# A change to a kernel

A Trainium2 kernel in Tile for eight cores. Each change is traced through the code before it is run; then its result is given, and at the end why.

## The inputs

From the reference program:

~~~python
D_MODEL = 1024
BATCH = 1
SEQ = 1024
DEPTH = 1
MEM_LEN = 256
HEAD_DIM = 64
N_DIFF_HEADS = 4
DIFF_V_DIM = 2 * HEAD_DIM
N_FOX_HEADS = 8
N_MEM_HEADS = 4
MEM_HEAD_DIM = D_MODEL // N_MEM_HEADS
D_FF = 4 * D_MODEL
N_BUCKETS = 32
MAX_DISTANCE = 128
Q_BLOCK = 128
EPS = 1e-6
DIFF_QK_W = N_DIFF_HEADS * 2 * HEAD_DIM
DIFF_V_W = N_DIFF_HEADS * DIFF_V_DIM
FOX_W = N_FOX_HEADS * HEAD_DIM
IN_SPLITS = [DIFF_QK_W, DIFF_QK_W, DIFF_V_W, FOX_W, FOX_W, FOX_W, N_FOX_HEADS, D_MODEL, D_MODEL]
IN_COLS = int(sum(IN_SPLITS))
IN_OFFSETS = [int(v) for v in np.cumsum(IN_SPLITS)[:-1]]
kernel_name = "hybrid_diff_fox_gated_block"
_drawn_inputs = setup_float32
def setup_float32(seed: int = 0) -> dict:
    key = jax.random.key(0)
    ks = jax.random.split(key, 24)
    n = lambda k, shape, s: jax.random.normal(k, shape, jnp.float32) * s
    gain = lambda k, shape: 1.0 + 0.02 * jax.random.normal(k, shape, jnp.float32)
    L = DEPTH
    return {
        "x": n(ks[0], (BATCH, SEQ, D_MODEL), 1.0),
        "mem": n(ks[1], (BATCH, MEM_LEN, D_MODEL), 1.0),
        "w_in": n(ks[2], (L, D_MODEL, IN_COLS), D_MODEL ** -0.5),
        "b_forget": 3.0 + n(ks[3], (L, N_FOX_HEADS), 1.0),
        "lambda_q1": n(ks[4], (L, HEAD_DIM), 0.1),
        "lambda_k1": n(ks[5], (L, HEAD_DIM), 0.1),
        "lambda_q2": n(ks[6], (L, HEAD_DIM), 0.1),
        "lambda_k2": n(ks[7], (L, HEAD_DIM), 0.1),
        "g_subln": gain(ks[8], (L, DIFF_V_DIM)),
        "rel_bias": n(ks[9], (N_BUCKETS, N_DIFF_HEADS), 0.5),
        "w_diff_out": n(ks[10], (L, DIFF_V_W, D_MODEL), DIFF_V_W ** -0.5),
        "w_fox_out": n(ks[11], (L, FOX_W, D_MODEL), FOX_W ** -0.5),
        "w_o": n(ks[12], (L, D_MODEL, D_MODEL), D_MODEL ** -0.5),
        "g_mix": gain(ks[13], (L, D_MODEL)),
        "g_mem_q": gain(ks[14], (L, D_MODEL)),
        "g_mem_kv": gain(ks[15], (L, D_MODEL)),
        "w_q_mem": n(ks[16], (L, D_MODEL, D_MODEL), D_MODEL ** -0.5),
        "w_kv_mem": n(ks[17], (L, D_MODEL, 2 * D_MODEL), D_MODEL ** -0.5),
        "w_o_mem": n(ks[18], (L, D_MODEL, D_MODEL), D_MODEL ** -0.5),
        "g_mlp": gain(ks[19], (L, D_MODEL)),
        "w1": n(ks[20], (L, D_MODEL, D_FF), D_MODEL ** -0.5),
        "w2": n(ks[21], (L, D_FF, D_MODEL), D_FF ** -0.5),
        "g_final": gain(ks[22], (D_MODEL,)),
    }
def setup_float32(seed=0):
    import zlib
    import numpy as np
    out = dict(_drawn_inputs(seed))
    spreads = {}
    factors = {'lambda_k1': 4.16,
     'lambda_q2': 4.423,
     'g_subln': 6.323,
     'g_mix': 3.188,
     'g_mem_q': 8.0,
     'g_mem_kv': 8.0,
     'g_mlp': 9.74,
     'g_final': 7.952}
    for name, (base, spread) in spreads.items():
        noise = np.random.default_rng([zlib.crc32(name.encode()), seed]).standard_normal(out[name].shape)
        drawn = base * np.exp(spread * noise) if base else spread * noise
        out[name] = __import__('jax').numpy.asarray(drawn.astype(out[name].dtype))
    for name, factor in factors.items():
        out[name] = (out[name] * factor).astype(out[name].dtype)
    return out
def setup_inputs():
    return {k: jnp.asarray(v).astype(jnp.bfloat16) for k, v in setup_float32(0).items()}
~~~

## The kernel

This version passes the check below. Parts that the changes do not touch are left out, as marked.

~~~python
import math
import numpy as np
import ml_dtypes
import concourse.bass as bass
import concourse.tile as tile
from concourse import mybir
from concourse.kernels.custom_comms.operand import DstId, remote_transfer
from concourse.libnrt import PhysicalAddress, get_dma_mask_from_physical, logical_to_physical_core_id
BF = mybir.dt.bfloat16
F32 = mybir.dt.float32
R32 = mybir.dt.float32r
F16 = mybir.dt.float16
AF = mybir.ActivationFunctionType
OP = mybir.AluOpType
AX = mybir.AxisListType
P = 128
D = 1024
NB = 8
EPS = 1e-6
BIG = 1e30
LAMBDA_INIT = 0.8 - 0.6
GROUPS = [list(range(8))]
ARMS = 256
def input_shard_spec():
    return {
        "rel_bias": (None, ("core_a", "core_b")),
        "b_forget": (None, ("core_a", "core_b", "hbm")),
    }
def _bf(a):
    return np.ascontiguousarray(a.astype(ml_dtypes.bfloat16))
def _buckets(dist):
    dist = np.maximum(dist, 0)
    d = np.maximum(dist, 1).astype(np.float32)
    large = 16 + (np.log(d / np.float32(16)) / np.float32(np.log(128 / 16)) * np.float32(16)).astype(np.int32)
    large = np.minimum(large, 31)
    return np.where(dist < 16, dist, large)
# ... lines 37 to 63 left out
def kernel(tc, ins, outs):
# ... lines 65 to 70 left out
    gscr = nc.dram_tensor("gscr", [1, 384], BF, kind="Internal")
    x = ins["x"][0]
    mem = ins["mem"][0]
    w_in = ins["w_in"][0]
    const = tc.alloc_tile_pool(name="const", bufs=1)
    wpool = tc.alloc_tile_pool(name="wpool", bufs=9)
    psum = tc.alloc_tile_pool(name="psum", bufs=1, space=bass.MemoryType.PSUM)
    turn = {"n": 0, "split": False}
    def bank(cols, dt, name, scores):
        if not turn["split"]:
            scores = turn["n"] % 4 != 3
            turn["n"] += 1
        return psum.tile([P, cols], dt, tag="s" if scores else "o", bufs=6 if scores else 2, name=name)
    def ps(name, scores=False):
        return bank(512, F32, name, scores)
    def psb(name, dt=F16):
        return bank(1024, dt, name, False)
    early = tc.alloc_tile_pool(name="early", bufs=1)
    gmx = const.tile([8, P], BF, name="gmx")
    nc.scalar.dma_start(out=gmx[:], in_=ins["g_mix"][0].rearrange("(k p) -> k p", p=P))
    ohs = const.tile([33, 384], BF, name="ohs")
    nc.scalar.dma_start(out=ohs[:], in_=oh_d[:, :])
    tabs = const.tile([33, 1], BF, name="tabs")
    nc.vector.memset(tabs[:], 1.0)
    nc.scalar.dma_start(out=tabs[0:32, :], in_=ins["rel_bias"][:, :])
    idt = const.tile([P, P], BF, name="idt")
    nc.scalar.dma_start(out=idt[:], in_=cb_d[:, 0:P])
    identb = idt[:]
    xts = [early.tile([P, D], BF, tag="xt", bufs=5, name="xt") for b in range(NB)]
    def load_x(b):
        nc.sync.dma_start(out=xts[b][:], in_=x[b * P:(b + 1) * P, :])
    wb = early.tile([P, NB, 449], BF, tag="wbt", name="wb")
    def wcols(c0, c1, off):
        nc.sync.dma_start(out=wb[:, :, c0:c1], in_=w_in[:, off].rearrange("(k p) c -> p k c", p=P))
    load_x(0)
# ... lines 106 to 120 left out
    QT = early.tile([P, D], R32, name="QT")
    KT = early.tile([P, D], R32, name="KT")
    Vall = early.tile([P, NB, 3, 65], F16, name="Vall")
    zf = early.tile([P, NB], F32, name="zf")
    rx = early.tile([P, NB], F32, name="rx")
    sx = early.tile([P, NB], F32, name="sx")
    nc.vector.memset(Vall[:, :, :, 64:65], 1.0)
    rcs = early.tile([P, P], BF, name="rcs")
    nc.vector.memset(rcs[:], 0.0)
    cs = early.tile([P, P], BF, name="cs")
    nc.vector.memset(cs[:], 0.0)
    CT = early.tile([P, P], BF, name="CT")
    nmax = early.tile([P, 2, NB], F32, name="nmax")
    mpart = early.tile([P, 2, NB, 2], F32, name="mpart")
    logf = early.tile([P, NB], F32, name="logf")
    incl = early.tile([P, NB], F32, name="incl")
    ones8 = early.tile([P, NB], F32, name="ones8")
    nc.vector.memset(ones8[:], 1.0)
    osend = const.tile([P, NB, 192], F16, name="osend")
    orecv = const.tile([P, NB, 192], F16, name="orecv")
    xTs = [None, None]
    order = {}
    lo, hi = slice(0, 64), slice(64, 128)
    bfor = const.tile([P, 1], BF, name="bfor")
    nc.gpsimd.dma_start(out=bfor[:], in_=ins["b_forget"][0:1, :].broadcast_to((P, 1)))
    cb = const.tile([P, cb_np.shape[1]], BF, name="cb")
    nc.sync.dma_start(out=cb[:], in_=cb_d[:, :])
    cf = const.tile([P, 2 * P], F32, name="cf")
    nc.sync.dma_start(out=cf[:], in_=cf_d[:, :])
    gin = const.tile([25, P], BF, name="gin")
    for i, nm in enumerate(("g_mem_q", "g_mem_kv", "g_mlp")):
        nc.gpsimd.dma_start(out=gin[8 * i:8 * i + 8, :], in_=ins[nm][0].rearrange("(k p) -> k p", p=P))
    nc.gpsimd.dma_start(out=gin[24:25, :], in_=ins["g_subln"][:, :])
    lqk = const.tile([P, 4, 64], BF, name="lqk")
    for i, nm in enumerate(("lambda_q1", "lambda_k1", "lambda_q2", "lambda_k2")):
        nc.gpsimd.dma_start(out=lqk[:, i, :], in_=ins[nm][0:1, :].broadcast_to((P, 64)))
    gfin = const.tile([P, D], BF, name="gfin")
    ident = const.tile([P, P], F16, name="ident")
# ... lines 159 to 162 left out
    xown = const.tile([P, D], BF, name="xown")
    nc.sync.dma_start(out=xown[:], in_=x[bass.ds(pid * P, P), :])
    mts = []
    for b in range(2):
        mt = early.tile([P, D], BF, tag="xt", bufs=5, name="mt")
        nc.sync.dma_start(out=mt[:], in_=mem[b * P:(b + 1) * P, :])
        mts.append(mt)
    nc.sync.dma_start(out=gfin[:], in_=ins["g_final"].rearrange("(o d) -> o d", o=1).broadcast_to((P, D)))
    wkv = early.tile([P, NB, 256], BF, name="wkv")
    w_kv = ins["w_kv_mem"][0]
    nc.sync.dma_start(out=wkv[:, :, 0:128], in_=w_kv[:, bass.ds(pid * P, P)].rearrange("(k p) c -> p k c", p=P))
    nc.sync.dma_start(out=wkv[:, :, 128:256], in_=w_kv[:, bass.ds(pid * P + 1024, P)].rearrange("(k p) c -> p k c", p=P))
    def wchunk(src, r0, nk, c0, ncol, name):
        t = wpool.tile([P, nk, ncol], BF, tag="w", name=name)
        h = nk // 2
        for i in range(2):
            r = r0 + i * h * P
            d = nc.sync.dma_start(
                out=t[:, i * h:(i + 1) * h, :], in_=src[r:r + h * P, c0:c0 + ncol].rearrange("(k p) c -> p k c", p=P))
            if len(wdmas) >= 3:
                tc.add_manual_dep(
                    d.ins, wdmas[-3].ins.name, mybir.DependencyInfo(mybir.DependencyClass.Sync, mybir.DependencyReason.DATA),
                    reason="few weight loads in flight")
            wdmas.append(d)
        return t
    wdmas = []
    wg = [wchunk(w_in, 0, 8, 3080 + 512 * i, 512, "wg") for i in range(4)]
    wfox = wchunk(ins["w_fox_out"][0], 0, 4, 0, 1024, "wfox")
    wdif = wchunk(ins["w_diff_out"][0], 0, 4, 0, 1024, "wdif")
    wo = [wchunk(ins["w_o"][0], 512 * i, 4, 0, 1024, "wo") for i in range(2)]
    wq = [wchunk(ins["w_q_mem"][0], 512 * i, 4, 0, 1024, "wq") for i in range(2)]
    wom = [wchunk(ins["w_o_mem"][0], 512 * i, 4, 0, 1024, "wom") for i in range(2)]
    w1 = [wchunk(ins["w1"][0], 0, 8, 512 * i, 512, "w1") for i in range(8)]
    w2 = [wchunk(ins["w2"][0], 1024 * (i % 4), 8, 512 * (i // 4), 512, "w2") for i in range(8)]
    mm = nc.tensor.matmul
    nhalf = const.tile([P, 1], F32, name="nhalf")
    nc.gpsimd.memset(nhalf[:], -0.5)
    epst = const.tile([P, 1], F32, name="epst")
    nc.gpsimd.memset(epst[:], EPS)
    gps = psb("gps", BF)
    nc.tensor.transpose(gps[:, 0:8], gmx[:, :], identb[0:8, 0:8])
    gcm = const.tile([P, 8], F32, name="gcm")
    nc.vector.tensor_scalar(gcm[:], gps[:, 0:8], 32.0, None, op0=OP.mult)
    g_mix = gcm[:]
    wv = early.tile([P, NB, 193], F16, name="wv")
    wqk = early.tile([P, NB, 256], R32, name="wqk")
    def gain(dst, c0, c1, eng):
        eng.tensor_tensor(dst, wb[:, :, c0:c1], g_mix.unsqueeze(2).broadcast_to((P, 8, c1 - c0)), op=OP.mult)
    def after(op, dep, why):
        tc.add_manual_dep(op.ins, dep.ins.name, mybir.DependencyInfo(mybir.DependencyClass.Sync, mybir.DependencyReason.DATA), reason=why)
        return op
    def row_sumsq(src, ss):
        junk = early.tile([P, D], BF, tag="junk", bufs=1, name="junk")
        nc.scalar.activation(junk[:], src[:], AF.Square, accum_out=ss)
    def rstd_of(ss, rs, n):
        ms = early.tile([P, n], F32, tag="ms", bufs=3, name="ms")
        nc.vector.tensor_scalar(ms[:], ss, D * EPS, None, op0=OP.add)
        nc.gpsimd.tensor_tensor(rs, ms[:], nhalf[:].broadcast_to((P, n)), op=OP.pow)
    def rms_rows(src):
        ss = early.tile([P, 1], F32, tag="ss", bufs=3, name="ss")
        rs = early.tile([P, 1], F32, tag="rs", bufs=3, name="rs")
        row_sumsq(src, ss[:])
        nc.gpsimd.tensor_scalar(ss[:], ss[:], D * EPS, None, op0=OP.add)
        nc.gpsimd.tensor_tensor(rs[:], ss[:], nhalf[:], op=OP.pow)
        xn = early.tile([P, D], F16, tag="xn", bufs=3, name="xn")
        order["xn"] = nc.gpsimd.tensor_scalar(xn[:], src[:], rs[:], None, op0=OP.mult)
        return xn
    def transp8(src, name, dt=F16):
        t = psb(name, dt)
        for k in range(8):
            nc.tensor.transpose(t[:, k * P:(k + 1) * P], src[:, k * P:(k + 1) * P], identb if dt == BF else ident)
        return t
    def bcast(g):
        return g.unsqueeze(2).broadcast_to((P, 8, P))
    def split2(dst, src, shape, nm):
        nc.vector.tensor_copy(dst(0), src)
        nc.vector.tensor_tensor(dst(1), src, dst(0), op=OP.subtract)
    bf32 = early.tile([P, 1], F32, name="bf32")
    nc.vector.tensor_copy(bf32[:], bfor[:])
    def xT_block(b):
        hb = b // 4
        if b % 4 == 0:
            xTs[hb] = early.tile([P, NB, 512], R32, tag="big", bufs=2, name="xT")
        tp = transp8(xts[b], "tp", BF)
        dst = xTs[hb][:, :, (b % 4) * P:(b % 4 + 1) * P]
        src = tp[:].rearrange("p (k t) -> p k t", k=8)
        if b in (1, 4):
            nc.scalar.activation(dst, src, AF.Copy)
        else:
            nc.vector.tensor_copy(dst, src)
        row_sumsq(xts[b], sx[:, b:b + 1])
    v_acc = {}
    def v_mm(b):
        lc = slice((b % 4) * P, (b % 4 + 1) * P)
        v_acc[b] = acc = ps("v")
        n = 193 if b < 4 else 192
        for k in range(8):
            mm(acc[:, 0:n], lhsT=xTs[b // 4][:, k, lc].bitcast(BF)[:, 1::2], rhs=wv[:, k, 0:n], start=(k == 0), stop=(k == 7))
    def z_late():
        acc = ps("zl")
        for b in range(4):
            for k in range(8):
                mm(acc[:, b:b + 1], lhsT=xTs[1][:, k, b * P:(b + 1) * P].bitcast(BF)[:, 1::2], rhs=wv[:, k, 192:193], start=(k == 0), stop=(k == 7))
        zt = early.tile([P, 4], F32, name="zt")
        nc.vector.tensor_tensor(zt[:], acc[:, 0:4], rx[:, 4:8], op=OP.mult)
        nc.vector.tensor_scalar(zf[:, 4:8], zt[:], bf32[:], None, op0=OP.add)
    def v_evac(b):
        nc.scalar.activation(
            Vall[:, b, :, 0:64], v_acc[b][:, 0:192].rearrange("p (g d) -> p g d", g=3), AF.Copy, scale=rx[:, b:b + 1])
        if b < 4:
            nc.vector.tensor_scalar(zf[:, b:b + 1], v_acc[b][:, 192:193], rx[:, b:b + 1], bf32[:], op0=OP.mult, op1=OP.add)
    qk_acc = {}
    def qk_mm(hb, t):
        for w0 in ((128, 0)[t],):
            acc = ps("qk", scores=(hb == 1 and t == 1))
            qk_acc[hb, t] = acc
            for k in range(8):
                mm(acc[:], lhsT=wqk[:, k, w0:w0 + 128], rhs=xTs[hb][:, k, :], start=(k == 0), stop=(k == 7))
    rbc = early.tile([P, 2, 512], F32, name="rbc")
    def r_rows():
        split2(lambda j: rcs[:, 8 * j:8 * j + 8], rx[:], [8], "spr")
        rtp = ps("rtp")
        mm(rtp[:, 0:P], lhsT=rcs[:], rhs=identb, start=True, stop=True)
        RT = early.tile([P, P], BF, name="RT")
        order["RT"] = nc.vector.tensor_copy(RT[:], rtp[:, 0:P])
        return RT
    rbps = {}
    def r_bcast(RT, hb):
        rbps[hb] = rbp = ps("rbp")
        for b in range(4):
            mm(rbp[:, b * P:(b + 1) * P], lhsT=sel[0:64, 4 * hb + b, :], rhs=RT[0:64, :], start=True, stop=True)
        nc.scalar.activation(rbc[:, hb, :], rbp[:], AF.Copy)
    def qk_evac(hb):
        c = slice(512 * hb, 512 * hb + 512)
        for (dst, t) in ((KT, 0), (QT, 1)):
            order["qk"] = nc.vector.tensor_tensor(dst[:, c], qk_acc[hb, t][:], rbc[:, hb, :], op=OP.mult)
    def forget():
        za = early.tile([P, NB], F32, name="za")
        nc.scalar.activation(za[:], zf[:], AF.Abs)
        ze = early.tile([P, NB], F32, name="ze")
        nc.scalar.activation(ze[:], za[:], AF.Exp, scale=-1.0)
        zl = early.tile([P, NB], F32, name="zl")
        nc.scalar.activation(zl[:], ze[:], AF.Ln, bias=1.0)
        after(nc.vector.scalar_tensor_tensor(logf[:], zf[:], 0.0, zl[:], op0=OP.min, op1=OP.subtract), order["RT"], "no wait before it")
    def cumul_mm():
        cps = ps("cps")
        mm(cps[:, 0:8], lhsT=cf[:, 0:P], rhs=logf[:], start=True, stop=True)
        mm(cps[:, 8:16], lhsT=cf[:, P:2 * P], rhs=logf[:], start=True, stop=True)
        tot = early.tile([P, NB], F32, name="tot")
        after(nc.vector.tensor_copy(tot[:], cps[:, 8:16]), order["qk"], "behind the queries")
        nc.vector.tensor_tensor_scan(incl[:], ones8[:], tot[:], 0.0, op0=OP.mult, op1=OP.add)
        excl = early.tile([P, NB], F32, name="excl")
        nc.vector.tensor_tensor(excl[:], tot[:], incl[:], op=OP.subtract)
        c8 = early.tile([P, NB], F32, name="c8")
        nc.vector.tensor_tensor(c8[:], excl[:], cps[:, 0:8], op=OP.subtract)
        split2(lambda j: cs[:, 64 + 8 * j:64 + 8 * j + 8], c8[:], [8], "spc")
        c8r = early.tile([P, NB], F32, name="c8r")
        nc.vector.tensor_tensor(c8r[:], c8[:], cs[:, 64:72], op=OP.subtract)
        order["cs"] = nc.vector.tensor_tensor(cs[:, 80:88], c8r[:], cs[:, 72:80], op=OP.subtract)
    def cumul_T():
        ctp = ps("ctp")
        mm(ctp[:, 0:P], lhsT=cs[:], rhs=identb, start=True, stop=True)
        nc.scalar.activation(CT[:], ctp[:, 0:P], AF.Copy)
    sbank, ploc, tloc, slots = {}, {}, {}, {"n": 0}
    def scores(units):
        seqs, views = [], []
        for hd in "df":
            t = ps("s" + hd, scores=True)
            rows = lo if hd == "d" else hi
            ops, off = [], 0
            for i, part in units:
                qs = slice(i * P, (i + 1) * P)
                k0 = part * 512
                k1 = min((i + 1) * P, k0 + 512)
                w = k1 - k0
                o = off - k0
                ops.append((off, off + w, QT[rows, qs], KT[rows, k0:k1]))
                if hd == "d":
                    for kb, hc in ((i - 1, 128), (i, 0)):
                        if k0 <= kb * P < k1:
                            for h in range(2):
                                ops.append((o + kb * P, o + kb * P + P, hank[:, h, hc:hc + P], half[lo, h, :]))
                else:
                    if k1 == (i + 1) * P:
                        for h in range(2):
                            ops.append((off + w - P, off + w, half[hi, 2 + h, :], half[hi, h, :]))
                    for kb in range(k0 // P, k1 // P):
                        ops.append((o + kb * P, o + kb * P + P, sel[hi, kb, :], CT[hi, :]))
                views.append((i, part, hd, t[:, off:off + w]))
                sbank.setdefault((i, hd), []).append((t[:, off:off + w], k0, w))
                off += w
            seqs.append((t, ops))
        for n in range(max(len(ops) for _, ops in seqs)):
            for t, ops in seqs:
                if n < len(ops):
                    mm(t[:, ops[n][0]:ops[n][1]], lhsT=ops[n][2], rhs=ops[n][3], start=(n == 0), stop=(n == len(ops) - 1))
        for i, part, hd, v in views:
            u = "df".index(hd)
            nc.vector.tensor_reduce(mpart[:, u, i, part:part + 1], v, axis=AX.X, op=OP.max)
        if units[0][0] < 4:
            iu = slice(units[0][0], units[-1][0] + 1, 2)
            nc.vector.tensor_scalar(nmax[:, :, iu], mpart[:, :, iu, 0], -0.125, None, op0=OP.mult)
        for i, part, hd, v in views:
            u = "df".index(hd)
            if part == 1:
                nc.vector.tensor_scalar(
                    nmax[:, u, i:i + 1], mpart[:, u, i, 0:1], mpart[:, u, i, 1:2], -0.125, op0=OP.max, op1=OP.mult)
    def probs(blocks):
        if "t" not in slots:
            slots["t"] = early.tile([P, 8, D], F16, tag="big", bufs=2, name="PP")
        for i in blocks:
            for u in range(2):
                slot, off = (2 * u + i // 2, 512 * (i % 2)) if i < 4 else (2 * (i % 2) + u, 0)
                ploc[i, "df"[u]] = slots["t"][:, slot, off:off + (i + 1) * P]
        for part in range(2):
            for i in blocks:
                for u in range(2):
                    for v, k0, w in sbank[i, "df"[u]][part:part + 1]:
                        nc.scalar.activation(ploc[i, "df"[u]][:, k0:k0 + w], v, AF.Exp, scale=0.125, bias=nmax[:, u, i:i + 1])
    def probs_T(blocks, hd):
        t = psb("pT")
        slot = 4 + slots["n"] % 4
        slots["n"] += 1
        dst = slots["t"][:, slot, :]
        n = 0
        for i in blocks:
            for h in hd:
                tloc[i, h] = dst[:, n * P:(n + i + 1) * P]
                for j in range(i + 1):
                    nc.tensor.transpose(t[:, n * P:(n + 1) * P], ploc[i, h][:, j * P:(j + 1) * P], ident)
                    n += 1
        nc.vector.tensor_copy(dst[:, 0:n * P], t[:, 0:n * P])
    def pv(blocks):
        o = ps("o")
        nb = len(blocks)
        seq = []
        for n, i in enumerate(blocks):
            for j in range(i + 1):
                seq.append((195 * n, 195 * n + 130, tloc[i, "d"][:, j * P:(j + 1) * P], Vall[:, j, 0:2, :].rearrange("p a b -> p (a b)"), j == 0, j == i))
            for j in range(i + 1):
                seq.append((195 * n + 130, 195 * n + 195, tloc[i, "f"][:, j * P:(j + 1) * P], Vall[:, j, 2, :], j == 0, j == i))
        for c0, c1, l, r, a, b in seq:
            mm(o[:, c0:c1], lhsT=l, rhs=r, start=a, stop=b)
        o3 = o[:, 0:195 * nb].rearrange("p (g d) -> p g d", g=3 * nb)
        rc = early.tile([P, 6, 1], F32, tag="rc", bufs=2, name="rc")
# ... lines 408 to 411 left out
    with tc.manual_schedule(engines={mybir.EngineType.PE, mybir.EngineType.Activation}):
# ... lines 413 to 415 left out
        grow = const.tile([1, 384], BF, name="grow")
        nc.vector.tensor_copy(grow[:], vps[0:1, 0:384])
        nc.gpsimd.dma_start(out=gscr[:, :], in_=grow[:])
        hank = const.tile([64, 2, 256], BF, name="hank")
# ... lines 420 to 431 left out
        gcol = const.tile([P, 25], F32, name="gcol")
        nc.vector.tensor_copy(gcol[:], gps[:, 0:25])
        gkv32 = const.tile([P, 8], F32, name="gkv32")
# ... lines 435 to 438 left out
        lpr = const.tile([P, 2, 64], F32, name="lpr")
        nc.vector.tensor_tensor(lpr[:], lqk[:, 0::2, :], lqk[:, 1::2, :], op=OP.mult)
        lsum = const.tile([P, 2], F32, name="lsum")
        nc.vector.tensor_reduce(lsum[:], lpr[:], axis=AX.X, op=OP.add)
        lex = const.tile([P, 2], F32, name="lex")
        nc.scalar.activation(lex[:], lsum[:], AF.Exp)
        nlam = const.tile([P, 1], F32, name="nlam")
        nc.vector.scalar_tensor_tensor(nlam[:], lex[:, 1:2], -LAMBDA_INIT, lex[:, 0:1], op0=OP.add, op1=OP.subtract)
        gsub8 = const.tile([P, 1], F32, name="gsub8")
        nc.vector.tensor_scalar(gsub8[:], g_sub, (1.0 - LAMBDA_INIT) * math.sqrt(128.0), None, op0=OP.mult)
        hTo = const.tile([P, NB, P], F16, name="hTo")
        xTo = const.tile([P, NB, P], BF, name="xTo")
# ... lines 451 to 470 left out
        RT = r_rows()
# ... lines 472 to 475 left out
        junk1 = early.tile([P, 1], F32, name="junk1")
        nc.scalar.activation(junk1[:], epst[:], AF.Exp)
        qk_evac(0)
        cumul_mm()
        r_bcast(RT, 1)
        tp = transp8(xown, "tpx", BF)
        after(nc.vector.tensor_copy(xTo[:], tp[:].rearrange("p (k t) -> p k t", k=8)), order["cs"], "behind the running sums")
        v_mm(5)
        v_evac(5)
        tph = transp8(xn_own, "tpo")
        v_mm(6)
        cumul_T()
        nc.scalar.activation(hTo[:], tph[:].rearrange("p (k t) -> p k t", k=8), AF.Copy)
        hgain = nc.gpsimd.tensor_tensor(hTo[:], hTo[:], bcast(g_mix), op=OP.mult)
        v_evac(6)
        turn["split"] = True
        scores([(0, 0), (2, 0)])
        scores([(1, 0)])
        scores([(3, 0)])
        xn_mem = [rms_rows(mts[b]) for b in range(2)]
        qk_mm(1, 0)
        probs([0, 2])
        probs([1])
        probs([3])
        qk_mm(1, 1)
        qk_evac(1)
        v_mm(7)
        v_evac(7)
        sig = const.tile([P, 2, NB, P], F16, name="sig")
        def gate(n, fs=range(4), acc=None, scores=False):
            acc = acc or ps("gate", scores)
            for f in fs:
                for k in range(8):
                    mm(acc[:, f * P:(f + 1) * P], lhsT=wg[n][:, k, f * P:(f + 1) * P], rhs=hTo[:, k, :], start=(k == 0), stop=(k == 7))
            return acc
        def gate_evac(n, acc):
            gi, hf = n // 2, n % 2
            th = const.tile([P, 512], F32, tag="ge", bufs=1, name="ge")
            nc.scalar.activation(th[:], acc[:], AF.Tanh, scale=0.5)
            nc.gpsimd.tensor_scalar(
                sig[:, gi, 4 * hf:4 * hf + 4, :].rearrange("p f t -> p (f t)"), th[:], 0.5, 0.5, op0=OP.mult, op1=OP.add)
        memT = early.tile([P, NB, 256], F16, name="memT")
        wkg = early.tile([P, NB, 256], F16, tag="wbt", name="wkg")
        after(nc.gpsimd.tensor_tensor(wkg[:], wkv[:], g_kv.unsqueeze(2).broadcast_to((P, 8, 256)), op=OP.mult), order["xn"], "behind the short ones")
        probs_T([0, 1], "df")
        probs_T([2], "df")
        probs_T([3], "df")
        scores([(4, 0)])
        scores([(4, 1)])
# ... lines 525 to 528 left out
        for i in range(5, 8):
# ... lines 530 to 535 left out
            if i == 5:
                for b in range(2):
                    tp = transp8(xn_mem[b], "tpm")
                    if b:
                        nc.scalar.activation(memT[:, :, b * P:(b + 1) * P], tp[:].rearrange("p (k t) -> p k t", k=8), AF.Copy)
                    else:
                        nc.vector.tensor_copy(memT[:, :, b * P:(b + 1) * P], tp[:].rearrange("p (k t) -> p k t", k=8))
            if i == 6:
                kvmine = const.tile([P, 512], F16, name="kvmine")
                kvall = const.tile([P, 8, 512], F16, name="kvall")
                acc = ps("kacc")
                for k in range(8):
                    mm(acc[:, 0:256], lhsT=wkg[:, k, 0:128], rhs=memT[:, k, :], start=(k == 0), stop=(k == 7))
                nc.vector.tensor_copy(kvmine[:, 0:256], acc[:, 0:256])
                acc = ps("vacc")
                for b in range(2):
                    for k in range(8):
                        mm(acc[:, b * P:(b + 1) * P], lhsT=memT[:, k, b * P:(b + 1) * P], rhs=wkg[:, k, 128:256], start=(k == 0), stop=(k == 7))
                nc.vector.tensor_copy(kvmine[:, 256:512], acc[:, 0:256])
            if i == 7:
                g0 = gate(0, scores=True)
            pv([i - 1])
        for hd in "df":
            probs_T([7], hd)
        gate_evac(0, g0)
        g1 = gate(1, range(2), scores=True)
        pv([7])
        after(nc.gpsimd.tensor_scalar(gfin[:], gfin[:], 32.0, None, op0=OP.mult), order["xn"], "behind the short ones")
        turn["split"] = False
        gate(1, range(2, 4), g1)
        gate_evac(1, g1)
        g2 = gate(2)
    with tc.collective(replica_groups=GROUPS, shared_outs=[kvall[:], orecv[:]], sems=2) as cc:
        inc = cc.remote_dma_broadcast_einops(kvall[:], kvmine[:], remote_sem=cc.sems[0], repeat="R p f -> S p R f")
        inc2 = cc.remote_dma_broadcast_einops(orecv[:], osend[:], remote_sem=cc.sems[1], rearrange="R p S f -> S p R f")
        cc.wait_inc(cc.sems[1], inc2, acquire=[orecv[:]])
        cc.wait_inc(cc.sems[0], inc, acquire=[kvall[:]])
    early.release()
    late = tc.alloc_tile_pool(name="late", bufs=1, reuse_waits="tile")
    def rstd_late(dst, ss, d, n):
        ms = late.tile([P, n], F32, tag="msl", bufs=2, name="msl")
        nc.vector.tensor_scalar(ms[:], ss, d * EPS, None, op0=OP.add)
        nc.gpsimd.tensor_tensor(dst, ms[:], nhalf[:].broadcast_to((P, n)), op=OP.pow)
    ones = late.tile([P, 1], BF, name="ones")
    nc.gpsimd.memset(ones[:], 1.0)
    near = late.tile([P, 3, D], BF, name="near")
    far = late.tile([P, 4, D], BF, name="far")
    ybT = late.tile([P, 4, P], F16, name="ybT")
    yaT = late.tile([P, 4, P], F16, name="yaT")
    mT = late.tile([P, NB, P], F16, name="mT")
    def proj_T(w, rhs, name, between=None):
        banks = [ps(name), ps(name)]
        for kh in range(2):
            if kh and between:
                between()
            for hf in range(2):
                for f in range(4):
                    c = (4 * hf + f) * P
                    for k in range(4):
                        mm(banks[hf][:, f * P:(f + 1) * P], lhsT=w[kh][:, k, c:c + P], rhs=rhs[:, 4 * kh + k, :],
                           start=(kh == 0 and f == 0 and k == 0), stop=(kh == 1 and f == 3 and k == 3))
        return banks
    def resid(banks, prev, g, nm, dt):
        xT = late.tile([P, NB, P], F32, tag=nm + "x", name=nm + "x")
        xg = late.tile([P, NB, P], dt, tag="xg", name=nm + "g")
        xs = late.tile([P, NB, P], BF, tag="xs", name=nm + "s")
        for hf in range(2):
            sl = slice(4 * hf, 4 * hf + 4)
            nc.vector.tensor_tensor(xT[:, sl, :], banks[hf][:].rearrange("p (f t) -> p f t", f=4), prev[:, sl, :], op=OP.add)
            nc.vector.tensor_tensor(xg[:, sl, :], xT[:, sl, :], g[:, sl].unsqueeze(2).broadcast_to((P, 4, P)), op=OP.mult)
            nc.scalar.activation(xs[:, sl, :], xT[:, sl, :], AF.Square)
        return xT, xg, xs
    def sumsq(xs, nm):
        sp = ps(nm)
        for k in range(8):
            mm(sp[:, 0:1], lhsT=xs[:, k, :], rhs=ones[:], start=(k == 0), stop=(k == 7))
        return sp
    with tc.manual_schedule(engines={mybir.EngineType.PE, mybir.EngineType.Activation}):
        dd = late.tile([P, 4, P], F32, name="dd")
        nc.vector.scalar_tensor_tensor(dd[:], orecv[:, 1::2, 0:128], nlam[:], orecv[:, 0::2, 0:128], op0=OP.mult, op1=OP.add)
        sq = late.tile([P, 4, P], F32, name="sq")
        s4 = late.tile([P, 4], F32, name="s4")
        nc.vector.tensor_tensor(sq[:], dd[:], dd[:], op=OP.mult)
        nc.vector.tensor_reduce(s4[:], sq[:], axis=AX.X, op=OP.add)
        r4 = late.tile([P, 4], F32, name="r4")
        rstd_late(r4[:], s4[:], 128, 4)
        tp = psb("ybt")
        yb = late.tile([P, NB, 64], F16, name="yb")
        nc.scalar.activation(yb[:], orecv[:, :, 128:192], AF.Copy)
        for k in range(4):
            nc.tensor.transpose(tp[:, k * P:(k + 1) * P], yb[:, 2 * k:2 * k + 2, :].rearrange("p a b -> p (a b)"), ident)
        nc.scalar.activation(ybT[:].rearrange("p k t -> p (k t)"), tp[:, 0:512], AF.Copy)
        gate_evac(2, g2)
        gate_evac(3, gate(3))
        ya = late.tile([P, 4, P], F16, name="ya")
        nc.vector.tensor_tensor(ya[:], dd[:], r4[:].unsqueeze(2).broadcast_to((P, 4, P)), op=OP.mult)
        def branch(w, rhs, hf, name):
            acc = ps(name)
            for f in range(4):
                for k in range(4):
                    mm(acc[:, f * P:(f + 1) * P], lhsT=w[:, k, (4 * hf + f) * P:(4 * hf + f + 1) * P], rhs=rhs[:, k, :], start=(k == 0), stop=(k == 3))
            return acc
        mbs = []
        for hf in range(2):
            bps = branch(wfox, ybT, hf, "bps")
            mb = late.tile([P, 512], F32, tag="mb", bufs=2, name="mb")
            nc.vector.tensor_tensor(mb[:], bps[:], sig[:, 1, 4 * hf:4 * hf + 4, :].rearrange("p f t -> p (f t)"), op=OP.mult)
            mbs.append(mb)
        tp = psb("yat")
        for k in range(4):
            nc.tensor.transpose(tp[:, k * P:(k + 1) * P], ya[:, k, :], ident)
        nc.scalar.activation(yaT[:].rearrange("p k t -> p (k t)"), tp[:, 0:512], AF.Copy, scale=gsub8[:])
        for hf in range(2):
            aps = branch(wdif, yaT, hf, "aps")
            ma = late.tile([P, 512], F32, tag="ma", bufs=2, name="ma")
            nc.vector.tensor_tensor(ma[:], aps[:], sig[:, 0, 4 * hf:4 * hf + 4, :].rearrange("p f t -> p (f t)"), op=OP.mult)
            nc.vector.tensor_tensor(mT[:, 4 * hf:4 * hf + 4, :].rearrange("p f t -> p (f t)"), ma[:], mbs[hf][:], op=OP.add)
        x1, x1g, x1s = resid(proj_T(wo, mT, "wo_"), xTo, g_mq, "x1", F16)
        rs1 = late.tile([P, 1], F32, name="rs1")
        nrs1 = late.tile([P, 1], F32, name="nrs1")
        def norm1():
            sp = sumsq(x1s, "ss1")
            rstd_late(rs1[:], sp[:, 0:1], D, 1)
            nc.vector.tensor_scalar(rs1[:], rs1[:], 2.0, None, op0=OP.mult)
            nc.vector.tensor_scalar(nrs1[:], rs1[:], -1.0, None, op0=OP.mult)
        qbk = proj_T(wq, x1g, "q_", norm1)
        qT = late.tile([P, NB, P], F16, tag="qT", name="qT")
        pm = late.tile([P, 4, 256], F16, name="pm")
        mx4 = late.tile([P, 4], F32, name="mx4")
        nb4 = late.tile([P, 4], F32, name="nb4")
        sm4 = late.tile([P, 4], F32, name="sm4")
        rc4 = late.tile([P, 4], F32, name="rc4")
        pT = late.tile([P, 8, P], F16, name="pT")
        oT = late.tile([P, NB, P], F16, tag="mT", name="oT")
# ... lines 670 to 708 left out
        aT = late.tile([P, 32, P], BF, name="aT")
        def up(c, acc, kh):
            for f in range(4):
                for k in range(4 * kh, 4 * kh + 4):
                    mm(acc[:, f * P:(f + 1) * P], lhsT=w1[c][:, k, f * P:(f + 1) * P], rhs=x2g[:, k, :],
                       start=(kh == 0 and f == 0 and k == 0), stop=(kh == 1 and f == 3 and k == 7))
        def relu2(c, acc):
            rl = late.tile([P, 512], BF, tag="rl", bufs=2, name="rl")
            nc.scalar.activation(rl[:], acc[:], AF.Relu)
            return nc.vector.tensor_tensor(aT[:, 4 * c:4 * c + 4, :].rearrange("p f t -> p (f t)"), rl[:], rl[:], op=OP.mult)
# ... lines 719 to 724 left out
        for c in range(2, 8):
            acc = ps("u")
            up(c, acc, 0)
            up(c, acc, 1)
            last = relu2(c, acc)
            if c < 4:
                ms = nc.gpsimd.memset((near, far)[c - 2][:], 0.0)
                tc.add_manual_dep(
                    ms.ins, last.ins.name, mybir.DependencyInfo(mybir.DependencyClass.Sync, mybir.DependencyReason.DATA),
                    reason="the queue is free from here")
        sp2 = sumsq(x2s, "ss2")
        ms2 = late.tile([P, 1], F32, name="ms2")
        nc.vector.tensor_scalar(ms2[:], sp2[:, 0:1], 1.0 / D, EPS, op0=OP.mult, op1=OP.add)
        rs2 = late.tile([P, 1], F32, name="rs2")
        nc.vector.reciprocal(rs2[:], ms2[:])
        x2b = late.tile([P, NB, P], BF, tag="qT", name="x2b")
        nc.vector.tensor_copy(x2b[:], x2[:])
        tp = psb("x2r", BF)
        for k in range(8):
            nc.tensor.transpose(tp[:, k * P:(k + 1) * P], x2b[:, k, :], identb)
        x2r = late.tile([P, D], BF, tag="sq", name="x2r")
        nc.vector.tensor_copy(x2r[:], tp[:])
        sqw = late.tile([P, 1], F32, name="sqw")
        nc.scalar.activation(sqw[:], epst[:], AF.Sqrt)
        yT = late.tile([P, NB, P], BF, tag="xg", name="yT")
        y = late.tile([P, D], F32, tag="x1x", name="y")
        yg = late.tile([P, D], F32, tag="x2x", name="yg")
        groups = ((0, 4), (4, 7), (7, 8))
        ssy = late.tile([P, len(groups)], F32, name="ssy")
        sb = late.tile([P, 1], F32, name="sb")
        sy = late.tile([P, 1], F32, name="sy")
        ry = late.tile([P, 1], F32, name="ry")
        junk = late.tile([P, D], BF, tag="dd", name="junkl")
        mine = late.tile([P, D], BF, name="mine")
        for h in range(2):
            t = slice(64 * h, 64 * h + 64)
            for g, (f0, f1) in enumerate(groups):
                n = f1 - f0
                yp = ps("y")
                for k in range(32):
                    for f in range(f0, f1):
                        w = w2[4 * (f // 4) + k // 8]
                        mm(yp[:, (f - f0) * 64:(f - f0 + 1) * 64], lhsT=w[:, k % 8, f % 4 * P:(f % 4 + 1) * P], rhs=aT[:, k, t],
                           start=(k == 0 and f == f0), stop=(k == 31 and f == f1 - 1))
                nc.vector.tensor_copy(yT[:, f0:f1, t], yp[:, 0:64 * n].rearrange("p (f t) -> p f t", f=n))
                tp = psb("yt", BF)
                for f in range(f0, f1):
                    nc.tensor.transpose(tp[0:64 * h + 64, (f - f0) * P:(f - f0 + 1) * P], yT[:, f, 0:64 * h + 64], identb)
                c = slice(f0 * P, f1 * P)
                nc.vector.scalar_tensor_tensor(y[t, c], tp[t, 0:n * P], rs2[t], x2r[t, c], op0=OP.mult, op1=OP.add)
                nc.scalar.activation(junk[t, c], y[t, c], AF.Square, accum_out=ssy[t, g:g + 1])
                nc.vector.tensor_tensor(yg[t, c], y[t, c], gfin[t, c], op=OP.mult)
                if g == 1:
                    nc.vector.scalar_tensor_tensor(sb[t], ssy[t, 0:1], D * EPS, ssy[t, 1:2], op0=OP.add, op1=OP.add)
            nc.scalar.activation(sy[t], ssy[t, 2:3], AF.Sqrt, bias=sb[t])
            nc.vector.reciprocal(ry[t], sy[t])
            nc.vector.tensor_scalar(mine[t, 0:640], yg[t, 0:640], ry[t], None, op0=OP.mult)
            nc.scalar.activation(mine[t, 640:D], yg[t, 640:D], AF.Copy, scale=ry[t])
    halves = (slice(0, 64), slice(64, P))
    with tc.collective(replica_groups=GROUPS, shared_outs=[near[:], far[:]], sems=4) as cc:
        for arm in tc.SwitchCoreId([mybir.EngineType.Pool], n=ARMS):
            rank = arm.logical % 8
            src = int(arm) % 128
            dst = logical_to_physical_core_id(arm.logical % 128 - rank, arm.node_id_4, trn_type="TRN2")
            if rank:
                to = PhysicalAddress.from_phys(dst, node_id=arm.node_id_4)
                for h, t in enumerate(halves):
                    cc.remote_dma_fused([remote_transfer(
                        dst_ids=[DstId(rid=to.rid, pnc=to.pnc)],
                        dma_engine_mask=get_dma_mask_from_physical(src, dst),
                        remote_sem=cc.sems[2 * h + rank // 4].sem,
                        src=mine[t, :],
                        dst=near[t, rank - 1, :] if rank < 4 else far[t, rank - 4, :],
                    )])
            else:
                cc.wait_entry_barrier(synchronizes=[near[:], far[:]])
                n_in = [0, 0]
                for r in range(1, 8):
                    other = logical_to_physical_core_id(arm.logical % 128 + r, arm.node_id_4, trn_type="TRN2")
                    n_in[r // 4] += bin(get_dma_mask_from_physical(other, src)).count("1")
                for h, t in enumerate(halves):
                    cc.wait_inc(cc.sems[2 * h], n_in[0], acquire=[near[t]])
                    cc.wait_inc(cc.sems[2 * h + 1], n_in[1], acquire=[far[t]])
    for t in halves:
        a, b = t.start, t.stop
        rows = out[0].rearrange("(r p) f -> p r f", p=P)
        nc.sync.dma_start(out=rows[a:b, 0, :], in_=mine[t, :])
        nc.sync.dma_start(out=rows[a:b, 1:4, :], in_=near[t, :, :])
        nc.sync.dma_start(out=rows[a:b, 4:8, :], in_=far[t, :, :])
    late.release()
    psum.release()
    wpool.release()
    const.release()
~~~

## The check

Each version is built for the chip and then run in the instruction-level simulator with its race detector on. The run must end, and the outputs must be finite and agree with the reference within bounds. A version can fail by a data race, a semaphore race, a deadlock, NaN or inf, wrong values, a read of memory that it has not written, or a refusal by the build. The simulator fills memory that was never written with NaN and refuses most reads of bytes that still belong to an earlier tile. Tile gives a tile its slot at its first write; tiles of one tag take their slots in the order in which the code first writes them, while other ready work may be reordered; a deadlock over slots is found when the kernel is built.

## Change 1, to the kernel above

~~~diff
--- before.py
+++ after.py
@@ -172,28 +172,40 @@
     w_kv = ins["w_kv_mem"][0]
     nc.sync.dma_start(out=wkv[:, :, 0:128], in_=w_kv[:, bass.ds(pid * P, P)].rearrange("(k p) c -> p k c", p=P))
     nc.sync.dma_start(out=wkv[:, :, 128:256], in_=w_kv[:, bass.ds(pid * P + 1024, P)].rearrange("(k p) c -> p k c", p=P))
-    def wchunk(src, r0, nk, c0, ncol, name):
-        t = wpool.tile([P, nk, ncol], BF, tag="w", name=name)
+    wdmas = []
+    def after(op, dep, why):
+        tc.add_manual_dep(op.ins, dep.ins.name, mybir.DependencyInfo(mybir.DependencyClass.Sync, mybir.DependencyReason.DATA), reason=why)
+        return op
+    def wload(t, src, r0, nk, c0, ncol):
         h = nk // 2
         for i in range(2):
             r = r0 + i * h * P
             d = nc.sync.dma_start(
                 out=t[:, i * h:(i + 1) * h, :], in_=src[r:r + h * P, c0:c0 + ncol].rearrange("(k p) c -> p k c", p=P))
+            if len(wdmas) == 8:
+                after(d, order["p"], "the probabilities have their room")
             if len(wdmas) >= 3:
                 tc.add_manual_dep(
                     d.ins, wdmas[-3].ins.name, mybir.DependencyInfo(mybir.DependencyClass.Sync, mybir.DependencyReason.DATA),
                     reason="few weight loads in flight")
             wdmas.append(d)
         return t
-    wdmas = []
-    wg = [wchunk(w_in, 0, 8, 3080 + 512 * i, 512, "wg") for i in range(4)]
+    def wchunk(src, r0, nk, c0, ncol, name, pool=None):
+        if pool is None:
+            t = wpool.tile([P, nk, ncol], BF, tag="w", name=name)
+        else:
+            t = pool.tile([P, nk, ncol], BF, tag="wl", bufs=3, name=name)
+        return wload(t, src, r0, nk, c0, ncol)
+    wg = [wchunk(w_in, 0, 8, 3080 + 512 * i, 512, "wg") for i in range(2)]
     wfox = wchunk(ins["w_fox_out"][0], 0, 4, 0, 1024, "wfox")
     wdif = wchunk(ins["w_diff_out"][0], 0, 4, 0, 1024, "wdif")
-    wo = [wchunk(ins["w_o"][0], 512 * i, 4, 0, 1024, "wo") for i in range(2)]
-    wq = [wchunk(ins["w_q_mem"][0], 512 * i, 4, 0, 1024, "wq") for i in range(2)]
-    wom = [wchunk(ins["w_o_mem"][0], 512 * i, 4, 0, 1024, "wom") for i in range(2)]
-    w1 = [wchunk(ins["w1"][0], 0, 8, 512 * i, 512, "w1") for i in range(8)]
-    w2 = [wchunk(ins["w2"][0], 1024 * (i % 4), 8, 512 * (i // 4), 512, "w2") for i in range(8)]
+    def more_weights():
+        big = early.tile([P, 2, NB, 512], BF, tag="big", bufs=2, name="wg23")
+        wg.extend(wload(big[:, i], w_in, 0, 8, 3080 + 512 * (2 + i), 512) for i in range(2))
+        wo.extend(wchunk(ins["w_o"][0], 512 * i, 4, 0, 1024, "wo") for i in range(2))
+        wq.extend(wchunk(ins["w_q_mem"][0], 512 * i, 4, 0, 1024, "wq") for i in range(2))
+        wom.extend(wchunk(ins["w_o_mem"][0], 512 * i, 4, 0, 1024, "wom") for i in range(2))
+    wo, wq, wom = [], [], []
     mm = nc.tensor.matmul
     nhalf = const.tile([P, 1], F32, name="nhalf")
     nc.gpsimd.memset(nhalf[:], -0.5)
@@ -208,9 +220,6 @@
     wqk = early.tile([P, NB, 256], R32, name="wqk")
     def gain(dst, c0, c1, eng):
         eng.tensor_tensor(dst, wb[:, :, c0:c1], g_mix.unsqueeze(2).broadcast_to((P, 8, c1 - c0)), op=OP.mult)
-    def after(op, dep, why):
-        tc.add_manual_dep(op.ins, dep.ins.name, mybir.DependencyInfo(mybir.DependencyClass.Sync, mybir.DependencyReason.DATA), reason=why)
-        return op
     def row_sumsq(src, ss):
         junk = early.tile([P, D], BF, tag="junk", bufs=1, name="junk")
         nc.scalar.activation(junk[:], src[:], AF.Square, accum_out=ss)
@@ -368,8 +377,6 @@
                 nc.vector.tensor_scalar(
                     nmax[:, u, i:i + 1], mpart[:, u, i, 0:1], mpart[:, u, i, 1:2], -0.125, op0=OP.max, op1=OP.mult)
     def probs(blocks):
-        if "t" not in slots:
-            slots["t"] = early.tile([P, 8, D], F16, tag="big", bufs=2, name="PP")
         for i in blocks:
             for u in range(2):
                 slot, off = (2 * u + i // 2, 512 * (i % 2)) if i < 4 else (2 * (i % 2) + u, 0)
@@ -378,7 +385,7 @@
             for i in blocks:
                 for u in range(2):
                     for v, k0, w in sbank[i, "df"[u]][part:part + 1]:
-                        nc.scalar.activation(ploc[i, "df"[u]][:, k0:k0 + w], v, AF.Exp, scale=0.125, bias=nmax[:, u, i:i + 1])
+                        order["p"] = nc.scalar.activation(ploc[i, "df"[u]][:, k0:k0 + w], v, AF.Exp, scale=0.125, bias=nmax[:, u, i:i + 1])
     def probs_T(blocks, hd):
         t = psb("pT")
         slot = 4 + slots["n"] % 4
@@ -489,12 +496,14 @@
         hgain = nc.gpsimd.tensor_tensor(hTo[:], hTo[:], bcast(g_mix), op=OP.mult)
         v_evac(6)
         turn["split"] = True
+        slots["t"] = early.tile([P, 8, D], F16, tag="big", bufs=2, name="PP")
         scores([(0, 0), (2, 0)])
         scores([(1, 0)])
         scores([(3, 0)])
         xn_mem = [rms_rows(mts[b]) for b in range(2)]
         qk_mm(1, 0)
         probs([0, 2])
+        more_weights()
         probs([1])
         probs([3])
         qk_mm(1, 1)
@@ -565,6 +574,7 @@
         gate(1, range(2, 4), g1)
         gate_evac(1, g1)
         g2 = gate(2)
+        g3 = gate(3)
     with tc.collective(replica_groups=GROUPS, shared_outs=[kvall[:], orecv[:]], sems=2) as cc:
         inc = cc.remote_dma_broadcast_einops(kvall[:], kvmine[:], remote_sem=cc.sems[0], repeat="R p f -> S p R f")
         inc2 = cc.remote_dma_broadcast_einops(orecv[:], osend[:], remote_sem=cc.sems[1], rearrange="R p S f -> S p R f")
@@ -572,6 +582,8 @@
         cc.wait_inc(cc.sems[0], inc, acquire=[kvall[:]])
     early.release()
     late = tc.alloc_tile_pool(name="late", bufs=1, reuse_waits="tile")
+    w1 = [wchunk(ins["w1"][0], 0, 8, 512 * i, 512, "w1", late if i in (1, 2, 4) else None) for i in range(8)]
+    w2 = [wchunk(ins["w2"][0], 1024 * (i % 4), 8, 512 * (i // 4), 512, "w2", late if i in (0, 3, 6) else None) for i in range(8)]
     def rstd_late(dst, ss, d, n):
         ms = late.tile([P, n], F32, tag="msl", bufs=2, name="msl")
         nc.vector.tensor_scalar(ms[:], ss, d * EPS, None, op0=OP.add)
@@ -626,7 +638,7 @@
             nc.tensor.transpose(tp[:, k * P:(k + 1) * P], yb[:, 2 * k:2 * k + 2, :].rearrange("p a b -> p (a b)"), ident)
         nc.scalar.activation(ybT[:].rearrange("p k t -> p (k t)"), tp[:, 0:512], AF.Copy)
         gate_evac(2, g2)
-        gate_evac(3, gate(3))
+        gate_evac(3, g3)
         ya = late.tile([P, 4, P], F16, name="ya")
         nc.vector.tensor_tensor(ya[:], dd[:], r4[:].unsqueeze(2).broadcast_to((P, 4, P)), op=OP.mult)
         def branch(w, rhs, hf, name):
@@ -749,13 +761,21 @@
         yT = late.tile([P, NB, P], BF, tag="xg", name="yT")
         y = late.tile([P, D], F32, tag="x1x", name="y")
         yg = late.tile([P, D], F32, tag="x2x", name="yg")
-        groups = ((0, 4), (4, 7), (7, 8))
-        ssy = late.tile([P, len(groups)], F32, name="ssy")
+        groups = ((4, 7), (7, 8))
+        ssy = late.tile([P, 3], F32, name="ssy")
         sb = late.tile([P, 1], F32, name="sb")
         sy = late.tile([P, 1], F32, name="sy")
         ry = late.tile([P, 1], F32, name="ry")
         junk = late.tile([P, D], BF, tag="dd", name="junkl")
         mine = late.tile([P, D], BF, name="mine")
+        def y_rows(t, c, acc, g):
+            nc.vector.scalar_tensor_tensor(y[t, c], acc, rs2[t], x2r[t, c], op0=OP.mult, op1=OP.add)
+            nc.scalar.activation(junk[t, c], y[t, c], AF.Square, accum_out=ssy[t, g:g + 1])
+            nc.vector.tensor_tensor(yg[t, c], y[t, c], gfin[t, c], op=OP.mult)
+        yp = ps("y")
+        for k in range(32):
+            mm(yp[:], lhsT=aT[:, k, :], rhs=w2[k // 8][:, k % 8, :], start=(k == 0), stop=(k == 31))
+        y_rows(slice(0, P), slice(0, 512), yp[:], 0)
         for h in range(2):
             t = slice(64 * h, 64 * h + 64)
             for g, (f0, f1) in enumerate(groups):
@@ -763,18 +783,14 @@
                 yp = ps("y")
                 for k in range(32):
                     for f in range(f0, f1):
-                        w = w2[4 * (f // 4) + k // 8]
-                        mm(yp[:, (f - f0) * 64:(f - f0 + 1) * 64], lhsT=w[:, k % 8, f % 4 * P:(f % 4 + 1) * P], rhs=aT[:, k, t],
+                        mm(yp[:, (f - f0) * 64:(f - f0 + 1) * 64], lhsT=w2[4 + k // 8][:, k % 8, f % 4 * P:(f % 4 + 1) * P], rhs=aT[:, k, t],
                            start=(k == 0 and f == f0), stop=(k == 31 and f == f1 - 1))
                 nc.vector.tensor_copy(yT[:, f0:f1, t], yp[:, 0:64 * n].rearrange("p (f t) -> p f t", f=n))
                 tp = psb("yt", BF)
                 for f in range(f0, f1):
                     nc.tensor.transpose(tp[0:64 * h + 64, (f - f0) * P:(f - f0 + 1) * P], yT[:, f, 0:64 * h + 64], identb)
-                c = slice(f0 * P, f1 * P)
-                nc.vector.scalar_tensor_tensor(y[t, c], tp[t, 0:n * P], rs2[t], x2r[t, c], op0=OP.mult, op1=OP.add)
-                nc.scalar.activation(junk[t, c], y[t, c], AF.Square, accum_out=ssy[t, g:g + 1])
-                nc.vector.tensor_tensor(yg[t, c], y[t, c], gfin[t, c], op=OP.mult)
-                if g == 1:
+                y_rows(t, slice(f0 * P, f1 * P), tp[t, 0:n * P], g + 1)
+                if g == 0:
                     nc.vector.scalar_tensor_tensor(sb[t], ssy[t, 0:1], D * EPS, ssy[t, 1:2], op0=OP.add, op1=OP.add)
             nc.scalar.activation(sy[t], ssy[t, 2:3], AF.Sqrt, bias=sb[t])
             nc.vector.reciprocal(ry[t], sy[t])
@@ -805,12 +821,15 @@
                 for h, t in enumerate(halves):
                     cc.wait_inc(cc.sems[2 * h], n_in[0], acquire=[near[t]])
                     cc.wait_inc(cc.sems[2 * h + 1], n_in[1], acquire=[far[t]])
+    rows = out[0].rearrange("(r p) f -> p r f", p=P)
+    st = None
     for t in halves:
-        a, b = t.start, t.stop
-        rows = out[0].rearrange("(r p) f -> p r f", p=P)
-        nc.sync.dma_start(out=rows[a:b, 0, :], in_=mine[t, :])
-        nc.sync.dma_start(out=rows[a:b, 1:4, :], in_=near[t, :, :])
-        nc.sync.dma_start(out=rows[a:b, 4:8, :], in_=far[t, :, :])
+        for r0, r1, src in ((0, 1, mine[t, :]), (1, 4, near[t, :, :]), (4, 8, far[t, :, :])):
+            dst = rows[t, r0, :] if r0 == 0 else rows[t, r0:r1, :]
+            d = nc.sync.dma_start(out=dst, in_=src)
+            if st is not None and r0 == 0:
+                after(d, st, "stores in the order of arrival")
+            st = d
     late.release()
     psum.release()
     wpool.release()
~~~

### Trace

1. The diff in order.
   - `wload`/`wchunk`/`more_weights`: pool tag "w" (9 slots), new late tag "wl" (3 slots), a third tile type in tag "big" (2 slots, `wg23`), and a dependency on `order["p"]` at `len(wdmas) == 8`.
   - `after` is defined earlier. `slots["t"]` is created before the scores, and `probs` records `order["p"]`.
   - `g3 = gate(3)` moves before the collective.
   - `w1`, `w2` are loaded after `early.release()`.
   - The first 512 output columns become one row-layout matmul chain. `groups`, `ssy` and `y_rows` are re-indexed.
   - The stores get one ordering edge.

2. Names. `more_weights` uses `wo`, `wq`, `wom`, set by `wo, wq, wom = [], [], []` before its call and only extended. `order = {}` precedes the loads. Is `order["p"]` set when read? Entries in `wdmas` at the first trip: `wg` 2x2, `wfox` 2, `wdif` 2, total 8. The ninth load is the first in `more_weights()`, traced after `probs([0, 2])`, whose exponentials set the key. Defined.

3. Tag "big". Sizes: `xT` 8·512·4 = 16384 B, `PP` 8·1024·2 = 16384, `wg23` 2·8·512·2 = 16384. The code's first writes run xT0, xT1, PP (exponentials of `probs([0, 2])`), wg23. So PP takes the slot of xT0, whose late readers are the queries, keys and values of blocks 0 to 3, all before the scores. wg23 takes the slot of xT1, last read by `qk_mm(1, 1)` and `v_mm(7)`, which stand after `more_weights()` in the code.

4. Could that be a cycle? The wg23 load sits on the SP queue and waits for `v_mm(7)`. `v_mm(7)` follows `probs([3])` and `qk_mm(1, 1)` on PE, and these need no load of the weight chain beyond inputs requested earlier. If wg23 took xT0's slot first, PP would wait for `v_mm(7)` while `qk_mm(1, 1)` needs a score bank that the exponentials free. The edge on `wdmas[8]` covers only the first half-load; `wdmas[9]` carries just the edge on `wdmas[6]`. Does it slip ahead? It writes the same tile, and tiles of one tag are first written in code order, PP before wg23. That fixes the slots.

5. Reads of `wg[2]`, `wg[3]`. These are `big[:, 0]` and `big[:, 1]`, shape [128, 8, 512], indexed as `wg[n][:, k, f*P:(f+1)*P]`. `wload` fills rows 0:4 and 4:8 of each with columns 3080+1024 and 3080+1536, the columns the old loop gave i = 2, 3. Both gates stand before `early.release()`, so no access outlives the pool.

6. Tag "w", nine slots. Order: wg0, wg1, wfox, wdif, wo0, wo1, wq0, wq1, wom0; tenth wom1 on wg0's slot, free after `gate(0)`. Then w1[0] on wg1, w1[3] on wfox, w1[5] on wdif, w1[6] and w1[7] on wo0 and wo1, w2[1] and w2[2] on wq0 and wq1, w2[4] and w2[5] on wom0 and wom1, w2[7] on w1[0]. Tag "wl": w1[1], w1[2], w1[4], then w2[0], w2[3], w2[6] on them.

7. Is there a cycle with the three-back edges? w2[0] waits for `up(1)`, which needs w1[1], earlier in the chain. w2[7] waits for `up(0)`. w2[3] waits for `up(2)`, w2[6] for `up(4)`; every w1 load precedes every w2 load, and no `up` reads a w2. wom1 waits for `gate(0)`, which needs only wg0. The graph runs one way. Loads into "wl" also wait for the early tiles beneath them, whose readers need none of w1.

8. Space, since "wl" adds 3·8192 = 24576 B to `late`. Printed large late tiles: near 6144, far 8192, ybT, yaT, yb, ya 4096, mT, xg, xs, dd, sq, qT, pm, pT, rl, mine 20480, x1x and x2x 8192, mb and ma 8192, aT 8192: 63488. With the two-slot `rl` counted twice by its 1024 B slots it is already 2048. Resumming the ten 2048 B items confirms 20480.

9. That sum is 14336 + 4096 + 20480 + 8192 + 8192 + 8192 = 63488, while `ma` and `mb` have two 2048 B slots each, hence 8192 together, and that is right. Late becomes 88064 B plus small columns. Printed early large tiles: xt 10240, wbt 7184, QT and KT 8192, Vall 3120, rcs, cs, CT and RT 1024, rbc 4096, junk 2048, xn 6144, wv 3088, wqk 8192, wkv 4096, memT 4096, big 32768: 94288 B. Early occupies the same place and is unchanged, so late lies about 6 KiB below a footprint that fits; lines 670 to 708 and 719 to 724 are left out and may add a little.

10. PSUM after the gate move. `g2`, `g3`, `ybt` are consecutive allocations; at most one in four goes to "o". Three live banks against six and two leave room, and `gate_evac(2, g2)`, `gate_evac(3, g3)` free them before `branch`. From `bps` up to the output stage the count equals the old one. `g3` reads `hTo`, final after `hgain`. No neighbour on PE waits for a later ACT instruction to make this bank.

11. New matmul. `yp[:]` is [128 tokens, 512]; lhsT `aT[:, k, :]` is [ff, tokens], rhs `w2[k // 8][:, k % 8, :]` is [ff, 512]. k = 0: w2[0] rows 0:128; k = 17: w2[2] rows 2048+128; k = 31: w2[3] rows 3072+896, last block. Columns are 0:512, because i // 4 = 0 there. Both operands are bfloat16. One start and one stop cover 512 fp32, exactly the bank limit that the Trainium skill's PSUM page gives for one matmul.

12. `y_rows(slice(0, P), slice(0, 512), yp[:], 0)`: the vector op has one PSUM tensor (acc), one SBUF tensor (x2r), and a [128,1] scalar; the same page allows one PSUM tensor input. It writes y, junk, yg columns 0:512 for all rows and ssy column 0.

13. Halves. h = 0, g = 0: f 4..6, `w2[4 + k // 8]`, columns f % 4 = 0..2, ssy column 1, then `sb` from columns 0 and 1, both written. g = 1: f = 7, ssy column 2. h = 1: `yT[:, f, 0:128]` reads both halves, the first written at h = 0. yT blocks 0..3 are never written; does anything read them? The loops touch only f 4..7. `mine[t, 0:640]` reads yg columns 0:512 and 512:896 at 0:640, and ACT reads 640:1024: all written.

14. Stores. `rows[t, 0, :]` names the former bytes. The sole edge goes from the first half's far store to the second half's mine store. The first half's waits in the arm precede the second half's, so the edge follows arrival order and cannot loop. Near and far keep their memsets, barrier and counts.

15. Weighing. No fault was met. The riskiest access is the wg23 load over xT1 while PP shares the tag; PP's earlier first write in the code and the release after `v_mm(7)` close it. The remaining doubt is space from the left-out lines and the builder's slot scheduling. The forecast is that the version should pass.

Verdict before the run: it passes the check (chance of passing: 81 in 100).

### Result

The version passed the check.

## Why change 1 passed

A near version deadlocked:

~~~text
concourse.bass_interp.DeadlockException: Deadlock detected!
Tile qk_670 (needed by I-671, InstMatmult from kernel.py::287) is waiting for a slot of tag 's' of pool 'psum' (bufs=6); all of that tag's slots are held by sd_580, sd_605, sd_620, sf_581, sf_606, sf_621.
Tile PP_556 (needed by I-662, InstActivation from kernel.py::386) is waiting for a slot of tag 'big' of pool 'early' (bufs=2); all of that tag's slots are held by wg23_557, xT_296.
Tile wom_577 (needed by I-578, InstDMACopy from kernel.py::180) is waiting for a slot of tag 'w' of pool 'wpool' (bufs=9); all of that tag's slots are held by wdif_199, wfox_196, wg_190, wg_193, wo_562, wo_565, wom_574, wq_568, wq_571.
[cut]
~~~

From that version to this one (the hunks that bear on the fault; 4 others are left out):

~~~diff
--- before.py
+++ after.py
@@ -180,4 +183,6 @@
             d = nc.sync.dma_start(
                 out=t[:, i * h:(i + 1) * h, :], in_=src[r:r + h * P, c0:c0 + ncol].rearrange("(k p) c -> p k c", p=P))
+            if len(wdmas) == 8:
+                after(d, order["p"], "the probabilities have their room")
             if len(wdmas) >= 3:
                 tc.add_manual_dep(
@@ -384,5 +386,5 @@
                 for u in range(2):
                     for v, k0, w in sbank[i, "df"[u]][part:part + 1]:
-                        nc.scalar.activation(ploc[i, "df"[u]][:, k0:k0 + w], v, AF.Exp, scale=0.125, bias=nmax[:, u, i:i + 1])
+                        order["p"] = nc.scalar.activation(ploc[i, "df"[u]][:, k0:k0 + w], v, AF.Exp, scale=0.125, bias=nmax[:, u, i:i + 1])
     def probs_T(blocks, hd):
         t = psb("pT")
@@ -496,5 +498,4 @@
         turn["split"] = True
         slots["t"] = early.tile([P, 8, D], F16, tag="big", bufs=2, name="PP")
-        more_weights()
         scores([(0, 0), (2, 0)])
         scores([(1, 0)])
@@ -503,4 +504,5 @@
         qk_mm(1, 0)
         probs([0, 2])
+        more_weights()
         probs([1])
         probs([3])
~~~

The place most likely to break is tag "big" with `bufs=2`, which must serve `xT` twice, then `PP` and `wg23`. By the check's rule, Tile gives a slot at first write, and tiles of one tag are first written in code order. In this version `more_weights()` stands after `probs([0, 2])`, so `PP` takes the slot that the first `xT` leaves. `wg23` then waits for the second `xT`, which `qk_mm(1, 1)` and `v_mm(7)` read last.

The near version called `more_weights()` before the scores, so the load of `wg23` came first in code. The message shows the cycle: `PP_556` waits while `wg23_557` and `xT_296` hold both slots. All six "s" banks are held by the sd and sf tiles of the three `scores` calls. `qk_670` needs a seventh bank; that is `qk_mm(1, 1)`, the only one with `scores=True`. The exponentials that would free a bank write `PP`, and `xT_296` cannot be released before `qk_mm(1, 1)` has read it. `wom_577`, waiting on tag "w", is likely downstream.

The edge `after(d, order["p"], "the probabilities have their room")` holds the first half-load behind those exponentials as well. The move without the edge was not run. The deadlock was found at build, so no program reached a chip.

The trace in hindsight. Steps 3 and 4 decided it: PP's first write precedes `wg23`'s, and the reverse order gives the cycle that the message prints.

Step 14 is false in "The first half's waits in the arm precede the second half's, so the edge follows arrival order": `cc.wait_inc` executes nothing by default. The stores of `near` and `far` wait through `acquire=[near[t]]` and `acquire=[far[t]]`. The one edge is safe because it runs forward, from the first half's far store to the second half's `mine` store.

Step 7's "which needs only wg0" is false: `gate(0)` also reads `hTo` and needs a bank.

Step 4's "`v_mm(7)` follows `probs([3])` and `qk_mm(1, 1)` on PE" is false for `probs([3])`, whose instructions are `nc.scalar.activation`. What ties PE to the exponentials is the score bank that `qk_mm(1, 1)` needs.

Step 3's claim about the first `xT`'s readers, and the space totals of steps 8 and 9, rested partly on left-out lines. The pass settles the space and slot doubts.

To carry over. When a new load joins a tag whose slots are all in use, place its first write in code after that of the tile whose writers must run before the other slot can be released. Then follow the reverse order through the PSUM banks to see whether it closes a cycle.
